# A change to a kernel

A Trainium2 kernel in Tile for eight cores. Each change is traced through the code before it is run; then its result is given, and at the end why.

## The inputs

From the reference program:

~~~python
D_MODEL = 1024
BATCH = 1
SEQ = 2048
DEPTH = 1
CHUNK = 64
D_MIX = 2 * D_MODEL
D_MLSTM = D_MIX // 2
D_CONV = D_MIX - D_MLSTM
N_HEADS = 4
HEAD_DIM = D_MLSTM // N_HEADS
CONV_WIDTH = 31
D_IN_PROJ = 5 * D_MLSTM + 2 * N_HEADS + 3 * D_CONV
EPS = 1e-6
M_INIT = -1e30
kernel_name = "hybrid_mlstm_conformer_conv_block"
_first_inputs = setup_float32
_narrow_inputs = setup_float32
_drawn_inputs = setup_float32
def setup_float32(seed: int = 0) -> dict:
    key = jax.random.key(0)
    ks = jax.random.split(key, 12)
    f32 = jnp.float32
    x = jax.random.normal(ks[0], (BATCH, SEQ, D_MODEL), f32)
    norm_g = 1.0 + 0.02 * jax.random.normal(ks[1], (DEPTH, D_MODEL), f32)
    w_in = jax.random.normal(ks[2], (DEPTH, D_MODEL, D_IN_PROJ), f32) * D_MODEL ** -0.5
    i_bias = 0.1 * jax.random.normal(ks[3], (DEPTH, N_HEADS), f32)
    f_bias = (jnp.linspace(3.0, 6.0, N_HEADS, dtype=f32)[None, :]
              + 0.1 * jax.random.normal(ks[4], (DEPTH, N_HEADS), f32))
    b_gates = jnp.concatenate([i_bias, f_bias], axis=-1)
    mh_norm_g = 1.0 + 0.02 * jax.random.normal(ks[5], (DEPTH, D_MLSTM), f32)
    conv_w = jax.random.normal(ks[6], (DEPTH, CONV_WIDTH, D_CONV), f32) * CONV_WIDTH ** -0.5
    conv_b = 0.02 * jax.random.normal(ks[7], (DEPTH, D_CONV), f32)
    conv_ln_g = 1.0 + 0.02 * jax.random.normal(ks[8], (DEPTH, D_CONV), f32)
    conv_ln_b = 0.02 * jax.random.normal(ks[9], (DEPTH, D_CONV), f32)
    w_out = jax.random.normal(ks[10], (DEPTH, D_MIX, D_MODEL), f32) * D_MIX ** -0.5
    final_norm_g = 1.0 + 0.02 * jax.random.normal(ks[11], (D_MODEL,), f32)
    return {"x": x, "norm_g": norm_g, "w_in": w_in, "b_gates": b_gates,
            "mh_norm_g": mh_norm_g, "conv_w": conv_w, "conv_b": conv_b,
            "conv_ln_g": conv_ln_g, "conv_ln_b": conv_ln_b, "w_out": w_out,
            "final_norm_g": final_norm_g}
def setup_float32(seed=0):
    import zlib
    import numpy as np
    out = dict(_first_inputs(seed))
    spreads = {}
    factors = {'norm_g': 2.764,
     'mh_norm_g': 7.209,
     'conv_b': 6.48,
     'conv_ln_g': 8.0,
     'conv_ln_b': 8.0,
     'final_norm_g': 2.828}
    for name, (base, spread) in spreads.items():
        noise = np.random.default_rng([zlib.crc32(name.encode()), seed]).standard_normal(out[name].shape)
        drawn = base * np.exp(spread * noise) if base else spread * noise
        out[name] = __import__('jax').numpy.asarray(drawn.astype(out[name].dtype))
    for name, factor in factors.items():
        out[name] = (out[name] * factor).astype(out[name].dtype)
    return out
def setup_float32(seed=0):
    out = dict(_narrow_inputs(seed))
    wider = {'mh_norm_g': 3.92, 'conv_ln_g': 5.44, 'conv_ln_b': 5.17, 'final_norm_g': 3.18}
    for name, times in wider.items():
        mean = out[name].mean()
        out[name] = (mean + times * (out[name] - mean)).astype(out[name].dtype)
    return out
def setup_float32(seed=0):
    import zlib
    import numpy as np
    out = dict(_drawn_inputs(seed))
    spreads = {}
    factors = {}
    for name, (base, spread) in spreads.items():
        noise = np.random.default_rng([zlib.crc32(name.encode()), seed]).standard_normal(out[name].shape)
        drawn = base * np.exp(spread * noise) if base else spread * noise
        out[name] = __import__('jax').numpy.asarray(drawn.astype(out[name].dtype))
    for name, factor in factors.items():
        out[name] = (out[name] * factor).astype(out[name].dtype)
    return out
def setup_inputs():
    return {k: jnp.asarray(v).astype(jnp.bfloat16) for k, v in setup_float32(0).items()}
~~~

## The kernel

This version passes the check below.

~~~python
import numpy as np
import ml_dtypes
import concourse.bass as bass
import concourse.tile as tile
from concourse import mybir
F32 = mybir.dt.float32
BF = mybir.dt.bfloat16
ACT = mybir.ActivationFunctionType
ALU = mybir.AluOpType
AX = mybir.AxisListType
GROUPS = [list(range(8))]
EPS = 1e-6
HC = ("core_a", "core_b")
def input_shard_spec():
    return {
        "conv_w": (None, None, HC),
        "conv_b": (None, HC),
        "conv_ln_g": (None, HC),
        "conv_ln_b": (None, HC),
        "mh_norm_g": (None, HC),
    }
def _const_tables():
    s = np.arange(128)
    idn = np.eye(128, dtype=np.float32)
    tri = (s[:, None] <= s[None, :]).astype(np.float32)
    neg = np.where(s[:, None] <= s[None, :], 0.0, -1e30).astype(np.float32)
    anti = np.zeros((128, 32), np.float32)
    for l in range(31):
        anti[30 - l, l] = 1.0
    mk = np.zeros((128, 16), np.float32)
    mk[s, s // 8] = 0.5
    f = np.concatenate([idn, tri, neg], 1)
    b = np.concatenate([idn, anti, mk], 1).astype(ml_dtypes.bfloat16)
    return f, b
def kernel(tc, ins, outs):
    nc = tc.nc
    pid = nc.partition_id()
    head = pid // 2
    half = pid % 2
    out = outs[0]
    x = ins["x"][0]
    win = ins["w_in"][0].rearrange("(k p) n -> p k n", p=128)
    wout_d = ins["w_out"][0].rearrange("(k p) n -> p k n", p=128)
    from contextlib import ExitStack
    with ExitStack() as es:
        P = es.enter_context(tc.tile_pool(name="main", bufs=1))
        XP = es.enter_context(tc.tile_pool(name="xp", bufs=2))
        WK = es.enter_context(tc.tile_pool(name="wk", bufs=2))
        SM = es.enter_context(tc.tile_pool(name="sm", bufs=1))
        PS = es.enter_context(tc.tile_pool(name="ps", bufs=8, space=bass.MemoryType.PSUM))
        DR = es.enter_context(tc.tile_pool(name="dr", bufs=1, space=bass.MemoryType.DRAM))
        def ps(shape, dt=F32):
            t = PS.tile([128, 512] if dt == F32 else [128, 1024], dt, tag="ps", name="ps")
            if len(shape) == 2:
                return t[:shape[0], :shape[1]]
            n = shape[1] * shape[2]
            return t[:shape[0], :n].rearrange("p (a b) -> p a b", b=shape[2])
        es.enter_context(tc.manual_schedule(engines={mybir.EngineType.PE, mybir.EngineType.DVE, mybir.EngineType.Activation, mybir.EngineType.Pool}))
        tf, tb = _const_tables()
        t_f = nc.inline_tensor(tf, name="ctabf")
        t_b = nc.inline_tensor(tb, name="ctabb")
        t_half = nc.inline_tensor(np.array([[0.0] * 128, [1.0] * 128], np.float32), name="chalf")
        def allgather(o, i, pat):
            with tc.collective(replica_groups=GROUPS, shared_outs=[o], sems=1) as cc:
                inc = cc.remote_dma_broadcast_einops(o, i, remote_sem=cc.sems[0], repeat=pat)
                cc.wait_inc(cc.sems[0], inc, acquire=[o])
        def alltoall(o, pairs, pat="R p S t -> S p R t"):
            with tc.collective(replica_groups=GROUPS, shared_outs=[o], sems=1) as cc:
                inc = 0
                for oo, ii in pairs:
                    inc += cc.remote_dma_broadcast_einops(oo, ii, remote_sem=cc.sems[0], rearrange=pat)
                cc.wait_inc(cc.sems[0], inc, acquire=[o])
        def rsqrt(o, i, n, p=128):
            nc.gpsimd.tensor_tensor(out=o, in0=i, in1=mhalf[:p, :n], op=ALU.pow)
        warm = P.tile([128, 512], BF, name="warm", tag="t_ct")
        nc.vector.memset(warm[:], 0.0)
        def warmup(n):
            pz = ps([128, 512])
            for i in range(n):
                nc.tensor.matmul(pz, warm[:, 0:128], warm[:], start=i == 0, stop=i == n - 1)
        warmup(12)
        onesf = P.tile([128, 128], F32, name="onesf")
        nc.vector.memset(onesf[:], 1.0)
        mhalf = SM.tile([128, 16], F32, name="mhalf")
        nc.vector.memset(mhalf[:], -0.5)
        va = P.tile([128, 8, 257], BF, name="va")
        nc.vector.memset(va[:, :, 256:257], 1.0)
        Z = SM.tile([128, 2, 48], BF, name="Z")
        nc.vector.memset(Z[:], 0.0)
        Pex = SM.tile([128, 9], F32, name="Pex")
        nc.vector.memset(Pex[:, 0:1], 0.0)
        cwn = SM.tile([31, 256], BF, name="cwn")
        nc.scalar.dma_start(cwn[:], ins["conv_w"][0])
        cB = P.tile([128, 176], BF, name="cB")
        nc.scalar.dma_start(cB[:], t_b[:, :])
        idb, anti, mk = cB[:, 0:128], cB[:, 128:160], cB[:, 160:176]
        gb = P.tile([128, 1024], BF, name="gb", tag="t_gb")
        nc.scalar.dma_start(gb[:], ins["norm_g"][0:1, :].partition_broadcast(128))
        xall = P.tile([128, 8, 1024], BF, name="xall", tag="xog")
        def xload(c):
            nc.sync.dma_start(xall[:, c, :], x[bass.ds(half * 1024 + c * 128, 128), :])
        wv = P.tile([128, 8, 261], BF, name="wv", tag="t_wv")
        nc.gpsimd.dma_start(wv[:, :, 256:261], win[:, :, bass.ds(head + 5120, 5)])
        xload(0)
        xload(1)
        xload(2)
        nc.sync.dma_start(wv[:, :, 0:256], win[:, :, bass.ds(head * 256 + 2048, 256)])
        xload(3)
        for c in range(4, 8):
            xload(c)
        xh = P.tile([32, 1024], BF, name="xh")
        nc.sync.dma_start(xh[:], x[bass.ds(half * 992, 32), :])
        hf = SM.tile([128, 1], F32, name="hf")
        nc.gpsimd.dma_start(hf[:], t_half[bass.ds(half, 1), :].rearrange("o p -> p o"))
        bgn = SM.tile([128, 2], BF, name="bgn")
        bgsrc = ins["b_gates"][0:1, :]
        nc.gpsimd.dma_start(bgn[:, 0:1], bgsrc[:, bass.ds(head, 1)].partition_broadcast(128))
        nc.gpsimd.dma_start(bgn[:, 1:2], bgsrc[:, bass.ds(head + 4, 1)].partition_broadcast(128))
        wall = P.tile([128, 4, 8, 256], BF, name="wall", tag="wog")
        def wload(i, off):
            w = wall[:, i] if i < 4 else P.tile([128, 8, 256], BF, name="w5", tag="t_w5")
            nc.sync.dma_start(w[:, :, :], win[:, :, bass.ds(head * 256 + off, 256)])
            return w
        pw = ps([128, 2, 32], BF)
        for m in range(2):
            nc.tensor.transpose(pw[:, m, 0:31], cwn[:, m * 128:(m + 1) * 128], anti[0:31, 0:31])
        uT = P.tile([128, 8, 1056], BF, name="uT")
        rs = SM.tile([128, 9, 2], F32, name="rs")
        G = SM.tile([128, 8, 2], F32, name="G")
        xs = [(xall[:, c, :], 128, 32 + 128 * c) for c in range(8)] + [(xh[:], 32, 0)]
        xns = {}
        def xg(i):
            xt, n, _ = xs[i]
            xns[i] = XP.tile([128, 1024], BF, name="xn", tag="xn", bufs=3)
            nc.vector.tensor_tensor(xns[i][:n, :], xt[:n, :], gb[:n, :], ALU.mult)
        def sq(i):
            xt, n, _ = xs[i]
            junk = XP.tile([128, 1024], BF, name="junk", tag="junk")
            nc.scalar.activation(junk[:n, :], xt[:n, :], ACT.Square, scale=1.0 / 32, accum_out=rs[:n, i, 0:1])
        def eps(i):
            n = xs[i][1]
            nc.vector.tensor_scalar(rs[:n, i, 0:1], rs[:n, i, 0:1], EPS, None, ALU.add)
            rsqrt(rs[:n, i, 1:2], rs[:n, i, 0:1], 1, n)
        def xn_(i):
            n = xs[i][1]
            nc.vector.tensor_scalar(xns[i][:n, :], xns[i][:n, :], rs[:n, i, 1:2], None, ALU.mult)
        def xT(i):
            _, n, col = xs[i]
            pa, pb = ps([128, 5, n], BF), ps([128, 3, n], BF)
            for k in range(8):
                nc.tensor.transpose(pa[:, k, :] if k < 5 else pb[:, k - 5, :], xns[i][:n, k * 128:(k + 1) * 128], idb[:n, :n])
            nc.vector.tensor_copy(uT[:, 0:5, col:col + n], pa)
            nc.scalar.copy(uT[:, 5:8, col:col + n], pb)
        def vproj(c):
            pv = ps([128, 261])
            for k in range(8):
                nc.tensor.matmul(pv, uT[:, k, 32 + 128 * c:160 + 128 * c], wv[:, k, :], start=k == 0, stop=k == 7)
            nc.scalar.copy(va[:, c, 0:256], pv[:, 0:256])
            nc.scalar.copy(G[:, c, :], pv[:, 256:261:4])
        warmup(4)
        xg(0)
        sq(0)
        xg(1)
        sq(1)
        eps(0)
        nc.vector.tensor_copy(Z[:, :, 8:39], pw[:, :, 0:31])
        xn_(0)
        eps(1)
        zdr = DR.tile([256, 48], BF, name="zdr")
        nc.scalar.dma_start(zdr[:].rearrange("(m p) k -> p m k", p=128), Z[:])
        wpad = P.tile([128, 16, 40], BF, name="wpad", tag="t_D")
        zv = zdr[:].rearrange("(g c) k -> c g k", c=16)
        for p_ in range(8):
            nc.sync.dma_start(wpad[p_::8, :, :], zv[:, :, 8 - p_:48 - p_])
        for c in range(9):
            if c:
                xn_(c)
            if c + 2 < 9:
                sq(c + 2)
                xg(c + 2)
            xT(c)
            if c < 2:
                warmup(3 - c)
            if c + 2 < 9:
                eps(c + 2)
            if c:
                vproj(c - 1)
        wg = wload(0, 6152)
        wa = wload(1, 5128)
        cF = P.tile([128, 384], F32, name="cF")
        nc.sync.dma_start(cF[:], t_f[:, :])
        idf, tri, neg = cF[:, 0:128], cF[:, 128:256], cF[:, 256:384]
        wk = wload(2, 1024)
        Wb = P.tile([128, 16, 40, 16], BF, name="Wb", tag="t_wb")
        for g in range(16):
            nc.gpsimd.tensor_tensor(
                out=Wb[:, g, :, :],
                in0=wpad[:, g, :].unsqueeze(2).to_broadcast([128, 40, 16]),
                in1=mk.unsqueeze(1).to_broadcast([128, 40, 16]), op=ALU.mult)
        def projT(w, m, n0, nn):
            p = ps([128, nn])
            for k in range(8):
                nc.tensor.matmul(p, w[:, k, m * 128:(m + 1) * 128], uT[:, k, n0:n0 + nn], start=k == 0, stop=k == 7)
            return p
        nc.vector.tensor_tensor(G[:], G[:], bgn[:].unsqueeze(1).to_broadcast([128, 8, 2]), ALU.add)
        Gi, Gf = G[:, :, 0], G[:, :, 1]
        e1 = SM.tile([128, 8], F32, name="e1")
        nc.scalar.activation(e1[:], Gf, ACT.Abs)
        nc.scalar.activation(e1[:], e1[:], ACT.Exp, scale=-1.0)
        nc.scalar.activation(e1[:], e1[:], ACT.Ln, bias=1.0)
        lf = SM.tile([128, 8], F32, name="lf")
        nc.vector.scalar_tensor_tensor(lf[:], Gf, 0.0, e1[:], ALU.min, ALU.subtract)
        nc.vector.tensor_tensor_scan(Pex[:, 1:9], onesf[:, 0:8], lf[:], 0.0, ALU.mult, ALU.add)
        ct = P.tile([128, 2, 8, 132], BF, name="ct", tag="t_ct")
        cg = P.tile([128, 16, 132], BF, name="cg", tag="t_cg")
        def glu(m, n):
            pg = projT(wg, m, 352 * n, 352)
            th = WK.tile([128, 512], BF, name="th", tag="th", bufs=3)
            nc.scalar.activation(th[:, 0:352], pg, ACT.Tanh, scale=0.5)
            pa = projT(wa, m, 352 * n, 352)
            nc.vector.scalar_tensor_tensor(
                ct[:, m, :, 44 * n:44 * n + 44].rearrange("c p j -> c j p"),
                th[:, 0:352].rearrange("c (j p) -> c j p", p=8), 1.0,
                pa.rearrange("c (j p) -> c j p", p=8), ALU.add, ALU.mult)
            if n == 0:
                nc.vector.tensor_scalar(ct[:, m, :, 0:4], ct[:, m, :, 0:4], hf[:], None, ALU.mult)
            if n == 2:
                for g in range(8 * m, 8 * m + 8):
                    nc.sync.dma_start(cg[:, g, :], ct[16 * (g % 8):16 * (g % 8) + 16, g // 8, :, :])
        glu(0, 0)
        pF = ps([128, 9])
        nc.tensor.matmul(pF, onesf[:], Pex[:], start=True, stop=False)
        nc.tensor.matmul(pF[:, 0:8], tri, lf[:], start=False, stop=True)
        Fs = SM.tile([128, 9], F32, name="Fs")
        nc.vector.tensor_copy(Fs[:], pF)
        ap_ = SM.tile([128, 8], F32, name="ap_")
        nc.vector.tensor_tensor(ap_[:], Gi, Fs[:, 0:8], ALU.subtract)
        glu(0, 1)
        pA = ps([8, 128])
        nc.tensor.transpose(pA, ap_[:], idf)
        aT = SM.tile([8, 128], F32, name="aT")
        nc.vector.tensor_copy(aT[:], pA)
        adr = DR.tile([8, 128], F32, name="adr")
        glu(0, 2)
        nc.scalar.dma_start(adr[:], aT[:])
        wq = wload(3, 0)
        wzc = wload(4, 7176)
        glu(1, 0)
        glu(1, 1)
        ar = P.tile([128, 1024], F32, name="ar", tag="t_ar")
        nc.scalar.dma_start(ar[:], adr[:].rearrange("(o c) t -> o (c t)", o=1).partition_broadcast(128))
        glu(1, 2)
        hm1 = SM.tile([128, 1], F32, name="hm1")
        nc.vector.tensor_scalar(hm1[:], hf[:], -1.0, 1e30, ALU.add, ALU.mult)
        cb = SM.tile([128, 256], BF, name="cb")
        nc.sync.dma_start(cb[:], ins["conv_b"][0:1, :].partition_broadcast(128))
        woz = P.tile([128, 8, 512], BF, name="woz")
        nc.sync.dma_start(woz[:, :, 0:256], win[:, :, bass.ds(head * 256 + 3072, 256)])
        nc.sync.dma_start(woz[:, :, 256:512], win[:, :, bass.ds(head * 256 + 4096, 256)])
        prm = SM.tile([128, 3, 2], BF, name="prm")
        for i, k in enumerate(("conv_ln_g", "conv_ln_b", "mh_norm_g")):
            nc.sync.dma_start(prm[:, i, :], ins[k][0].rearrange("(k p) -> p k", p=128))
        wo = P.tile([128, 16, 1024], BF, name="wout")
        for i in (2, 3, 0, 1):
            nc.sync.dma_start(wo[:, 4 * i:4 * i + 4, :], wout_d[:, 4 * i:4 * i + 4, :])
        fgb = P.tile([128, 1024], BF, name="fgb", tag="t_gb")
        nc.sync.dma_start(fgb[:], ins["final_norm_g"].rearrange("(o d) -> o d", o=1).partition_broadcast(128))
        kT = P.tile([128, 2, 1024], BF, name="kT")
        kn = P.tile([128, 8, 256], BF, name="kn", tag="t_kn")
        kw1 = P.tile([128, 8, 256], BF, name="kw1", tag="t_kw")
        cm = P.tile([128, 1024], F32, name="cm", tag="t_cm")
        nml = SM.tile([128, 1], F32, name="nml")
        w1 = SM.tile([128, 8], F32, name="w1")
        for n in range(2):
            for m in range(2):
                p = projT(wk, m, 32 + 512 * n, 512)
                if m == 0:
                    nc.scalar.activation(kT[:, m, 512 * n:512 * n + 512], p, ACT.Copy, scale=1.0 / 16)
                else:
                    nc.vector.tensor_scalar(kT[:, m, 512 * n:512 * n + 512], p, 1.0 / 16, None, ALU.mult)
            if n == 0:
                nc.vector.tensor_tensor_scan(cm[:], ar[:], ar[:], -1e30, ALU.max, ALU.max)
                nc.vector.tensor_scalar(nml[:], cm[:, 1023:1024], -1.0, None, ALU.mult)
                nc.scalar.activation(w1[:], ap_[:], ACT.Exp, bias=nml[:])
        lng2 = SM.tile([128, 2, 2], F32, name="lng2")
        nc.vector.tensor_scalar(lng2[:], prm[:, 0:2, :], 0.5, None, ALU.mult)
        lng4 = SM.tile([128, 2, 2], F32, name="lng4")
        nc.vector.tensor_scalar(lng4[:], prm[:, 0:2, :], 0.25, None, ALU.mult)
        mhg = SM.tile([128, 2], F32, name="mhg")
        nc.vector.tensor_scalar(mhg[:], prm[:, 2, :], 0.5, None, ALU.mult)
        def kt(c):
            pk = ps([128, 2, 128], BF)
            for d in range(2):
                nc.tensor.transpose(pk[:, d, :], kT[:, d, c * 128:(c + 1) * 128], idb)
            nc.scalar.copy(kn[:, c, :], pk)
            nc.vector.tensor_scalar(kw1[:, c, :], kn[:, c, :], w1[:, c:c + 1], None, ALU.mult)
        y = P.tile([128, 8, 256], BF, name="y", tag="t_y")
        for b in range(4):
            p = ps([128, 512])
            for gi in range(4):
                g = 4 * b + gi
                for s in range(5):
                    nc.tensor.matmul(
                        p[:, gi * 128:(gi + 1) * 128], cg[:, g, 4 - s:132 - s],
                        Wb[:, g, 8 * s:8 * s + 8, :].rearrange("p q c -> p (q c)"),
                        start=s == 0, stop=s == 4)
            for gi in range(4):
                g = 4 * b + gi
                nc.vector.tensor_tensor(
                    y[:, :, 16 * g:16 * g + 16],
                    p[:, gi * 128:(gi + 1) * 128].rearrange("j (q c) -> j q c", q=8),
                    cb[:, 16 * g:16 * g + 16].unsqueeze(1).to_broadcast([128, 8, 16]), ALU.add)
            kt(2 * b)
            kt(2 * b + 1)
        st = SM.tile([128, 8, 2], F32, name="st")
        bss = SM.tile([128, 8, 6], F32, name="bss")
        for q in range(8):
            nc.vector.bn_stats(bss[:, q, :], y[:, q, :])
        for q in range(8):
            nc.vector.bn_aggr(st[:, q, :], bss[:, q, :])
        sta = SM.tile([128, 4, 2, 16], F32, name="sta")
        allgather(sta[:].rearrange("p h a f -> p (h a) f"), st[:].rearrange("p q f -> p (q f)"), "R p f -> S p R f")
        qT = P.tile([128, 2, 1024], BF, name="qT")
        def qproj(m, n):
            p = projT(wq, m, 32 + 512 * n, 512)
            nc.scalar.copy(qT[:, m, 512 * n:512 * n + 512], p)
        qproj(0, 0)
        Cx = P.tile([128, 516], BF, name="Cx")
        for d in range(2):
            pC = ps([128, 257])
            for c in range(8):
                nc.tensor.matmul(pC, kw1[:, c, d * 128:(d + 1) * 128], va[:, c, :], start=c == 0, stop=c == 7)
            nc.vector.tensor_copy(Cx[:, d * 257:(d + 1) * 257], pC)
        nc.vector.tensor_tensor(Cx[:, 514:516].bitcast(F32), cm[:, 1023:1024], Fs[:, 8:9], ALU.add)
        Cr8 = P.tile([128, 8, 516], BF, name="Cr8", tag="xog")
        allgather(Cr8[:], Cx[:], "R p f -> S p R f")
        Cr = P.tile([128, 516], BF, name="Cr")
        nc.sync.dma_start(Cr[:].unsqueeze(1), Cr8[:, bass.ds(head * 2, 1), :])
        qproj(1, 0)
        qproj(0, 1)
        qproj(1, 1)
        sel = SM.tile([128, 4, 16], F32, name="sel")
        nc.vector.tensor_tensor(sel[:], sta[:, :, 1, :], sta[:, :, 0, :], ALU.subtract)
        nc.vector.scalar_tensor_tensor(sel[:], sel[:], hf[:], sta[:, :, 0, :], ALU.mult, ALU.add)
        sv = sel[:].rearrange("p h (q f) -> p f q h", f=2)
        mv = SM.tile([128, 2, 8], F32, name="mv")
        nc.vector.tensor_reduce(mv[:, 0, :], sv[:, 0], AX.X, ALU.add)
        nc.vector.tensor_scalar(mv[:, 0, :], mv[:, 0, :], 0.25, None, ALU.mult)
        dm = SM.tile([128, 8, 4], F32, name="dm")
        nc.vector.tensor_tensor(dm[:], sv[:, 0], mv[:, 0, :].unsqueeze(2).to_broadcast([128, 8, 4]), ALU.subtract)
        nc.vector.tensor_tensor(dm[:], dm[:], dm[:], ALU.mult)
        nc.vector.tensor_tensor(dm[:], dm[:], sv[:, 1], ALU.add)
        nc.vector.tensor_reduce(mv[:, 1, :], dm[:], AX.X, ALU.add)
        nc.vector.tensor_scalar(mv[:, 1, :], mv[:, 1, :], 0.25, EPS, ALU.mult, ALU.add)
        lr = SM.tile([128, 8], F32, name="lr")
        rsqrt(lr[:], mv[:, 1, :], 8)
        late = P.tile([128, 4, 2, 1024], BF, name="late", tag="wog")
        szc = late[:, 0]
        yn = late[:, 1].rearrange("p a (b c) -> p (a b) c", c=256)
        cT = late[:, 2]
        rc = late[:, 3].rearrange("p m (P R t) -> p m P R t", P=2, R=8)
        cTs = cT.rearrange("p m (P S t) -> p m P S t", P=2, S=8)
        def zcproj(m, n):
            p = projT(wzc, m, 32 + 512 * n, 512)
            th = WK.tile([128, 512], BF, name="th", tag="th", bufs=3)
            nc.scalar.activation(th[:], p, ACT.Tanh, scale=0.5)
            nc.vector.scalar_tensor_tensor(szc[:, m, 512 * n:512 * n + 512], th[:], 1.0, p, ALU.add, ALU.mult)
        def silu_m(m):
            pq = ps([128, 8, 128], BF)
            for q in range(8):
                nc.tensor.transpose(pq[:, q, :], yn[:, q, m * 128:(m + 1) * 128], idb)
            pt = pq.rearrange("p q j -> p j q")
            tv = WK.tile([128, 1024], BF, name="tv", bufs=1)
            th2 = WK.tile([128, 1024], BF, name="th2", bufs=1)
            nc.scalar.activation(th2[:].rearrange("p (j q) -> p j q", q=8), pt, ACT.Tanh, scale=lng2[:, 0, m:m + 1], bias=lng2[:, 1, m:m + 1])
            nc.vector.tensor_scalar(tv[:].rearrange("p (j q) -> p j q", q=8), pt, lng4[:, 0, m:m + 1], lng4[:, 1, m:m + 1], ALU.mult, ALU.add)
            nc.vector.tensor_tensor(tv[:], tv[:], szc[:, m, :], ALU.mult)
            nc.vector.tensor_scalar(th2[:], th2[:], 1.0, None, ALU.add)
            nc.vector.tensor_tensor(cT[:, m, :], th2[:], tv[:], ALU.mult)
        zcproj(0, 0)
        for q in range(8):
            nc.vector.tensor_scalar(yn[:, q, :], y[:, q, :], mv[:, 0, q:q + 1], lr[:, q:q + 1], ALU.subtract, ALU.mult)
        Mcb = SM.tile([128, 9], F32, name="Mcb")
        nc.vector.scalar_tensor_tensor(Mcb[:, 0:1], Cr[:, 514:516].bitcast(F32), hf[:], hm1[:], ALU.mult, ALU.add)
        nc.vector.tensor_scalar(cm[:], cm[:], Mcb[:, 0:1], None, ALU.max)
        nc.vector.tensor_copy(Mcb[:, 1:9], cm[:].rearrange("p (c t) -> p c t", t=128)[:, :, 127])
        w2 = SM.tile([128, 8], F32, name="w2")
        nc.vector.tensor_tensor(w2[:], ap_[:], Mcb[:, 1:9], ALU.subtract)
        so = SM.tile([128, 8], F32, name="so")
        nc.vector.tensor_tensor(so[:], Mcb[:, 0:8], Mcb[:, 1:9], ALU.subtract)
        zcproj(0, 1)
        nc.scalar.activation(w2[:], w2[:], ACT.Exp)
        nc.scalar.activation(so[:], so[:], ACT.Exp)
        rb = P.tile([128, 8, 128], BF, name="rb", tag="t_rb")
        cmv = cm[:].rearrange("p (c t) -> p c t", t=128)
        for c in range(8):
            nc.scalar.activation(rb[:, c, :], cmv[:, c, :], ACT.Exp, scale=-1.0, bias=Mcb[:, c:c + 1])
        nm = P.tile([128, 8, 128], F32, name="nm", tag="t_ar")
        nc.vector.scalar_tensor_tensor(nm[:], cmv, -1.0, neg.unsqueeze(1).to_broadcast([128, 8, 128]), ALU.mult, ALU.add)
        D = P.tile([128, 8, 128], BF, name="D", tag="t_D")
        silu_m(0)
        kw2 = P.tile([128, 8, 256], BF, name="kw2")
        for c in range(7):
            nc.vector.tensor_scalar(kw2[:, c, :], kn[:, c, :], w2[:, c:c + 1], None, ALU.mult)
        Cf = P.tile([128, 2, 257], F32, name="Cf")
        Cb = P.tile([128, 8, 2, 257], BF, name="Cb", tag="xog")
        nc.vector.tensor_scalar(Cf[:].rearrange("p a b -> p (a b)"), Cr[:, 0:514], hf[:], None, ALU.mult)
        nc.scalar.copy(Cb[:, 0], Cf[:])
        zcproj(1, 0)
        for c in range(8):
            nc.scalar.activation(D[:, c, :], nm[:, c, :], ACT.Exp, bias=ap_[:, c:c + 1])
        zcproj(1, 1)
        qs = P.tile([128, 2, 1024], BF, name="qs", tag="t_kw")
        wT = P.tile([128, 8, 128], BF, name="wT")
        for h4 in range(2):
            p = ps([128, 4, 128])
            for ci in range(4):
                c = 4 * h4 + ci
                for d in range(2):
                    nc.tensor.matmul(p[:, ci, :], kT[:, d, c * 128:(c + 1) * 128], qT[:, d, c * 128:(c + 1) * 128], start=d == 0, stop=d == 1)
            nc.vector.tensor_tensor(wT[:, 4 * h4:4 * h4 + 4, :], D[:, 4 * h4:4 * h4 + 4, :], p, ALU.mult)
        silu_m(1)
        pM = ps([128, 8])
        for c in range(8):
            nc.tensor.transpose(pM[:, c:c + 1], cm[0:1, c * 128:(c + 1) * 128], idf[0:1, 0:1])
        em = SM.tile([128, 8], F32, name="em")
        def rec(c):
            for d in range(2):
                pC = ps([128, 257])
                nc.tensor.matmul(pC, kw2[:, c, d * 128:(d + 1) * 128], va[:, c, :], start=True, stop=True)
                nc.vector.scalar_tensor_tensor(Cf[:, d, :], Cf[:, d, :], so[:, c:c + 1], pC, ALU.mult, ALU.add)
            nc.scalar.copy(Cb[:, c + 1], Cf[:])
        ssq = SM.tile([128, 8], F32, name="ssqh")
        Dn = SM.tile([128, 8], F32, name="Dn")
        fac = SM.tile([128, 8], F32, name="fac")
        hmTt = P.tile([128, 2, 2, 8, 64], BF, name="hmTt", tag="t_cm")
        hmT = [hmTt[:, i] for i in range(2)]
        rh = [P.tile([128, 2, 8, 64], BF, name=f"rh{i}") for i in range(2)]
        thos, szs, hzs = {}, {}, {}
        def oz(c):
            p = ps([128, 512])
            for k in range(8):
                nc.tensor.matmul(p, uT[:, k, 32 + 128 * c:160 + 128 * c], woz[:, k, :], start=k == 0, stop=k == 7)
            tho = thos[c] = WK.tile([128, 512], BF, name="tho", tag="th", bufs=3)
            nc.scalar.activation(tho[:], p, ACT.Tanh, scale=0.5)
            sz = szs[c] = WK.tile([128, 256], BF, name="sz", bufs=3)
            nc.vector.scalar_tensor_tensor(sz[:], tho[:, 256:512], 1.0, p[:, 256:512], ALU.add, ALU.mult)
        def num(c):
            tho, sz = thos[c], szs[c]
            pn = ps([128, 257])
            nc.tensor.matmul(pn, wT[:, c, :], va[:, c, :], start=True, stop=False)
            for d in range(2):
                nc.tensor.matmul(pn, qs[:, d, c * 128:(c + 1) * 128], Cb[:, c, d, :], start=False, stop=d == 1)
            n_ = WK.tile([128, 256], BF, name="n_")
            nc.vector.scalar_tensor_tensor(n_[:], tho[:, 0:256], 1.0, pn[:, 0:256], ALU.add, ALU.mult)
            jk = WK.tile([128, 256], BF, name="jk")
            nc.scalar.activation(jk[:], n_[:], ACT.Square, scale=1.0 / 16, accum_out=ssq[:, c:c + 1])
            sl = slice(c, c + 1)
            nc.vector.scalar_tensor_tensor(Dn[:, sl], pn[:, 256:257], pn[:, 256:257], em[:, sl], ALU.mult, ALU.max)
            nc.vector.scalar_tensor_tensor(ssq[:, sl], Dn[:, sl], 4 * EPS, ssq[:, sl], ALU.mult, ALU.add)
            rsqrt(fac[:, sl], ssq[:, sl], 1)
            hz = hzs[c] = WK.tile([128, 256], BF, name="hz")
            nc.vector.scalar_tensor_tensor(hz[:], n_[:], fac[:, sl], sz[:], ALU.mult, ALU.mult)
        def tr(c):
            hz = hzs[c]
            pt = ps([128, 2, 128], BF)
            for d in range(2):
                nc.tensor.transpose(pt[:, d, :], hz[:, d * 128:(d + 1) * 128], idb)
            hv = hmT[c // 4].rearrange("p d (c s) t -> p d c (s t)", s=2)
            nc.scalar.activation(hv[:, 0, c % 4, :], pt[:, 0, :], ACT.Copy, scale=mhg[:, 0:1])
            nc.scalar.activation(hv[:, 1, c % 4, :], pt[:, 1, :], ACT.Copy, scale=mhg[:, 1:2])
        def send(pi):
            alltoall(rh[pi][:], [(rh[pi][:, d], hmT[pi][:, d]) for d in range(2)])
        pp = {}
        def op_conv(pi):
            for nh in range(2):
                pp[pi, nh] = ps([128, 512])
                for kt in range(8):
                    l = rc[:, kt % 2, pi, 2 * (kt // 2):2 * (kt // 2) + 2, :].rearrange("p a t -> p (a t)")
                    nc.tensor.matmul(pp[pi, nh], l, wo[:, 8 + kt, nh * 512:(nh + 1) * 512], start=kt == 0, stop=False)
        def op_hm(pi):
            xr = xrt[:, pi]
            yf = P.tile([128, 1024], F32, name=f"yf{pi}", tag=("t_ct", "t_cg")[pi])
            s2 = SM.tile([128, 4], F32, name=f"s2{pi}")
            jk2 = XP.tile([128, 1024], BF, name="jk2", tag="junk")
            for nh in range(2):
                cs = slice(nh * 512, (nh + 1) * 512)
                for kt in range(8):
                    l = rh[pi][:, kt % 2, 2 * (kt // 2):2 * (kt // 2) + 2, :].rearrange("p a t -> p (a t)")
                    nc.tensor.matmul(pp[pi, nh], l, wo[:, kt, cs], start=False, stop=kt == 7)
                nc.vector.tensor_tensor(yf[:, cs], pp[pi, nh], xr[:, cs], ALU.add)
                nc.scalar.activation(jk2[:, cs], yf[:, cs], ACT.Square, scale=1.0 / 32, accum_out=s2[:, nh:nh + 1])
            nc.vector.scalar_tensor_tensor(s2[:, 2:3], s2[:, 0:1], EPS, s2[:, 1:2], ALU.add, ALU.add)
            rsqrt(s2[:, 3:4], s2[:, 2:3], 1)
            yo = P.tile([128, 1024], BF, name=f"yo{pi}", tag=("t_rb", "t_D")[pi])
            nc.vector.scalar_tensor_tensor(yo[:], yf[:], s2[:, 3:4], fgb[:], ALU.mult, ALU.mult)
            return yo
        og = [P.tile([128, 8, 1024], BF, name=f"og{i}", tag=("xog", "t_wb")[i]) for i in range(2)]
        def gather(pi, yo):
            allgather(og[pi][:], yo[:], "R p d -> S p R d")
            for a in range(2):
                r0 = a * 1024 + pi * 512
                nc.sync.dma_start(
                    out[0, r0:r0 + 512, :].rearrange("(R i) d -> i R d", R=8),
                    og[pi][64 * a:64 * a + 64, :, :])
        alltoall(late[:, 3], [(rc[:, m, pi], cTs[:, m, pi]) for m in range(2) for pi in range(2)])
        rec(0)
        oz(0)
        nc.vector.tensor_tensor(em[:], Fs[:, 0:8], pM, ALU.add)
        nc.scalar.activation(em[:], em[:], ACT.Exp, scale=-2.0)
        rec(1)
        for d in range(2):
            nc.vector.tensor_tensor(qs[:, d, :], qT[:, d, :], rb[:].rearrange("p c t -> p (c t)"), ALU.mult)
        oz(1)
        rec(2)
        num(0)
        xrt = P.tile([128, 2, 1024], BF, name="xrt", tag="t_kn")
        for pi in range(2):
            for a in range(2):
                nc.sync.dma_start(xrt[64 * a:64 * a + 64, pi, :], x[bass.ds(pid * 64 + (a * 1024 + pi * 512), 64), :])
        oz(2)
        rec(3)
        num(1)
        tr(0)
        oz(3)
        rec(4)
        num(2)
        tr(1)
        oz(4)
        rec(5)
        num(3)
        tr(2)
        oz(5)
        rec(6)
        num(4)
        tr(3)
        send(0)
        oz(6)
        num(5)
        tr(4)
        oz(7)
        num(6)
        tr(5)
        num(7)
        op_conv(0)
        tr(6)
        tr(7)
        send(1)
        y0 = op_hm(0)
        gather(0, y0)
        op_conv(1)
        y1 = op_hm(1)
        gather(1, y1)
~~~

## The check

Each version is built for the chip and then run in the instruction-level simulator with its race detector on. The run must end, and the outputs must be finite and agree with the reference within bounds. A version can fail by a data race, a semaphore race, a deadlock, NaN or inf, wrong values, a read of memory that it has not written, or a refusal by the build. The simulator fills memory that was never written with NaN and refuses most reads of bytes that still belong to an earlier tile. Tile gives a tile its slot at its first write; tiles of one tag take their slots in the order in which the code first writes them, while other ready work may be reordered; a deadlock over slots is found when the kernel is built. The race detector takes semaphore waits and drains, with what follows from them, as order. Queue order serves between TensorE's matmuls and transposes, except in the row-tile case below; on another engine it does not order a compute instruction's write after an earlier compute instruction's read, whatever the distance. It also counts as data races, when nothing orders them, two engines on one PSUM bank and 32-partition quadrant, reads included; two matmuls from different row tiles of one tiling mode into one bank and quadrant; and two Pool instructions in which different Q7 cores both read or both write the same 16 partitions, the cores being counted from each operand's start partition. A wait on an engine's compute instruction covers its earlier compute instructions. Most reads of SBUF or PSUM bytes last written under another tensor's name are refused, padding included.

## Change 1, to the kernel above

~~~diff
--- before.py
+++ after.py
@@ -316,15 +316,22 @@
         bss = SM.tile([128, 8, 6], F32, name="bss")
         for q in range(8):
             nc.vector.bn_stats(bss[:, q, :], y[:, q, :])
+        late = P.tile([128, 4, 2, 1024], BF, name="late", tag="wog")
+        szc = late[:, 0]
+        yn = late[:, 1].rearrange("p a (b c) -> p (a b) c", c=256)
+        cT = late[:, 2]
+        rc = late[:, 3].rearrange("p m (P R t) -> p m P R t", P=2, R=8)
+        cTs = cT.rearrange("p m (P S t) -> p m P S t", P=2, S=8)
+        def zcproj(m, n):
+            p = projT(wzc, m, 32 + 512 * n, 512)
+            th = WK.tile([128, 512], BF, name="th", tag="th", bufs=3)
+            nc.scalar.activation(th[:], p, ACT.Tanh, scale=0.5)
+            return lambda: nc.vector.scalar_tensor_tensor(szc[:, m, 512 * n:512 * n + 512], th[:], 1.0, p, ALU.add, ALU.mult)
+        z00 = zcproj(0, 0)
         for q in range(8):
             nc.vector.bn_aggr(st[:, q, :], bss[:, q, :])
         sta = SM.tile([128, 4, 2, 16], F32, name="sta")
         allgather(sta[:].rearrange("p h a f -> p (h a) f"), st[:].rearrange("p q f -> p (q f)"), "R p f -> S p R f")
-        qT = P.tile([128, 2, 1024], BF, name="qT")
-        def qproj(m, n):
-            p = projT(wq, m, 32 + 512 * n, 512)
-            nc.scalar.copy(qT[:, m, 512 * n:512 * n + 512], p)
-        qproj(0, 0)
         Cx = P.tile([128, 516], BF, name="Cx")
         for d in range(2):
             pC = ps([128, 257])
@@ -336,9 +343,7 @@
         allgather(Cr8[:], Cx[:], "R p f -> S p R f")
         Cr = P.tile([128, 516], BF, name="Cr")
         nc.sync.dma_start(Cr[:].unsqueeze(1), Cr8[:, bass.ds(head * 2, 1), :])
-        qproj(1, 0)
-        qproj(0, 1)
-        qproj(1, 1)
+        z00()
         sel = SM.tile([128, 4, 16], F32, name="sel")
         nc.vector.tensor_tensor(sel[:], sta[:, :, 1, :], sta[:, :, 0, :], ALU.subtract)
         nc.vector.scalar_tensor_tensor(sel[:], sel[:], hf[:], sta[:, :, 0, :], ALU.mult, ALU.add)
@@ -354,17 +359,16 @@
         nc.vector.tensor_scalar(mv[:, 1, :], mv[:, 1, :], 0.25, EPS, ALU.mult, ALU.add)
         lr = SM.tile([128, 8], F32, name="lr")
         rsqrt(lr[:], mv[:, 1, :], 8)
-        late = P.tile([128, 4, 2, 1024], BF, name="late", tag="wog")
-        szc = late[:, 0]
-        yn = late[:, 1].rearrange("p a (b c) -> p (a b) c", c=256)
-        cT = late[:, 2]
-        rc = late[:, 3].rearrange("p m (P R t) -> p m P R t", P=2, R=8)
-        cTs = cT.rearrange("p m (P S t) -> p m P S t", P=2, S=8)
-        def zcproj(m, n):
-            p = projT(wzc, m, 32 + 512 * n, 512)
-            th = WK.tile([128, 512], BF, name="th", tag="th", bufs=3)
-            nc.scalar.activation(th[:], p, ACT.Tanh, scale=0.5)
-            nc.vector.scalar_tensor_tensor(szc[:, m, 512 * n:512 * n + 512], th[:], 1.0, p, ALU.add, ALU.mult)
+        zcproj(0, 1)()
+        z10 = zcproj(1, 0)
+        for q in range(8):
+            nc.vector.tensor_scalar(yn[:, q, :], y[:, q, :], mv[:, 0, q:q + 1], lr[:, q:q + 1], ALU.subtract, ALU.mult)
+        z10()
+        zcproj(1, 1)()
+        qT = P.tile([128, 2, 1024], BF, name="qT")
+        def qproj(m, n):
+            p = projT(wq, m, 32 + 512 * n, 512)
+            nc.scalar.copy(qT[:, m, 512 * n:512 * n + 512], p)
         def silu_m(m):
             pq = ps([128, 8, 128], BF)
             for q in range(8):
@@ -377,9 +381,7 @@
             nc.vector.tensor_tensor(tv[:], tv[:], szc[:, m, :], ALU.mult)
             nc.vector.tensor_scalar(th2[:], th2[:], 1.0, None, ALU.add)
             nc.vector.tensor_tensor(cT[:, m, :], th2[:], tv[:], ALU.mult)
-        zcproj(0, 0)
-        for q in range(8):
-            nc.vector.tensor_scalar(yn[:, q, :], y[:, q, :], mv[:, 0, q:q + 1], lr[:, q:q + 1], ALU.subtract, ALU.mult)
+        qproj(0, 0)
         Mcb = SM.tile([128, 9], F32, name="Mcb")
         nc.vector.scalar_tensor_tensor(Mcb[:, 0:1], Cr[:, 514:516].bitcast(F32), hf[:], hm1[:], ALU.mult, ALU.add)
         nc.vector.tensor_scalar(cm[:], cm[:], Mcb[:, 0:1], None, ALU.max)
@@ -388,28 +390,29 @@
         nc.vector.tensor_tensor(w2[:], ap_[:], Mcb[:, 1:9], ALU.subtract)
         so = SM.tile([128, 8], F32, name="so")
         nc.vector.tensor_tensor(so[:], Mcb[:, 0:8], Mcb[:, 1:9], ALU.subtract)
-        zcproj(0, 1)
         nc.scalar.activation(w2[:], w2[:], ACT.Exp)
         nc.scalar.activation(so[:], so[:], ACT.Exp)
-        rb = P.tile([128, 8, 128], BF, name="rb", tag="t_rb")
+        kw2 = P.tile([128, 8, 256], BF, name="kw2")
+        for c in range(7):
+            nc.gpsimd.tensor_scalar(kw2[:, c, :], kn[:, c, :], w2[:, c:c + 1], None, ALU.mult)
+        silu_m(0)
         cmv = cm[:].rearrange("p (c t) -> p c t", t=128)
-        for c in range(8):
-            nc.scalar.activation(rb[:, c, :], cmv[:, c, :], ACT.Exp, scale=-1.0, bias=Mcb[:, c:c + 1])
         nm = P.tile([128, 8, 128], F32, name="nm", tag="t_ar")
         nc.vector.scalar_tensor_tensor(nm[:], cmv, -1.0, neg.unsqueeze(1).to_broadcast([128, 8, 128]), ALU.mult, ALU.add)
+        qproj(1, 0)
         D = P.tile([128, 8, 128], BF, name="D", tag="t_D")
-        silu_m(0)
-        kw2 = P.tile([128, 8, 256], BF, name="kw2")
-        for c in range(7):
-            nc.vector.tensor_scalar(kw2[:, c, :], kn[:, c, :], w2[:, c:c + 1], None, ALU.mult)
+        for c in range(8):
+            nc.scalar.activation(D[:, c, :], nm[:, c, :], ACT.Exp, bias=ap_[:, c:c + 1])
+        silu_m(1)
+        qproj(0, 1)
         Cf = P.tile([128, 2, 257], F32, name="Cf")
         Cb = P.tile([128, 8, 2, 257], BF, name="Cb", tag="xog")
         nc.vector.tensor_scalar(Cf[:].rearrange("p a b -> p (a b)"), Cr[:, 0:514], hf[:], None, ALU.mult)
         nc.scalar.copy(Cb[:, 0], Cf[:])
-        zcproj(1, 0)
+        rb = P.tile([128, 8, 128], BF, name="rb", tag="t_rb")
         for c in range(8):
-            nc.scalar.activation(D[:, c, :], nm[:, c, :], ACT.Exp, bias=ap_[:, c:c + 1])
-        zcproj(1, 1)
+            nc.scalar.activation(rb[:, c, :], cmv[:, c, :], ACT.Exp, scale=-1.0, bias=Mcb[:, c:c + 1])
+        qproj(1, 1)
         qs = P.tile([128, 2, 1024], BF, name="qs", tag="t_kw")
         wT = P.tile([128, 8, 128], BF, name="wT")
         for h4 in range(2):
@@ -419,11 +422,12 @@
                 for d in range(2):
                     nc.tensor.matmul(p[:, ci, :], kT[:, d, c * 128:(c + 1) * 128], qT[:, d, c * 128:(c + 1) * 128], start=d == 0, stop=d == 1)
             nc.vector.tensor_tensor(wT[:, 4 * h4:4 * h4 + 4, :], D[:, 4 * h4:4 * h4 + 4, :], p, ALU.mult)
-        silu_m(1)
         pM = ps([128, 8])
         for c in range(8):
             nc.tensor.transpose(pM[:, c:c + 1], cm[0:1, c * 128:(c + 1) * 128], idf[0:1, 0:1])
         em = SM.tile([128, 8], F32, name="em")
+        nc.vector.tensor_tensor(em[:], Fs[:, 0:8], pM, ALU.add)
+        nc.scalar.activation(em[:], em[:], ACT.Exp, scale=-2.0)
         def rec(c):
             for d in range(2):
                 pC = ps([128, 257])
@@ -506,8 +510,6 @@
         alltoall(late[:, 3], [(rc[:, m, pi], cTs[:, m, pi]) for m in range(2) for pi in range(2)])
         rec(0)
         oz(0)
-        nc.vector.tensor_tensor(em[:], Fs[:, 0:8], pM, ALU.add)
-        nc.scalar.activation(em[:], em[:], ACT.Exp, scale=-2.0)
         rec(1)
         for d in range(2):
             nc.vector.tensor_tensor(qs[:, d, :], qT[:, d, :], rb[:].rearrange("p c t -> p (c t)"), ALU.mult)
~~~

### Trace

1. The diff, hunk by hunk.
   - Hunk 1: `late` (pool `main`, tag `"wog"`, bufs=1), its views and `zcproj` move up to just after `bn_stats`. `zcproj` now returns a lambda that writes `szc`. `z00 = zcproj(0, 0)` is issued there. `qT`, `qproj` and `qproj(0, 0)` leave this place.
   - Hunk 2: `qproj(1, 0)`, `qproj(0, 1)`, `qproj(1, 1)` leave; `z00()` stands in their place.
   - Hunk 3: the remaining `zcproj` calls and the `yn` writes come after `rsqrt(lr...)`; `qT` and `qproj` are defined after them.
   - Hunk 4: `zcproj(0, 0)` and the old `yn` loop become `qproj(0, 0)`.
   - Hunk 5: `kw2` goes to Pool; `silu_m(0)`, `qproj(1, 0)`, the `D` exps, `silu_m(1)`, `qproj(0, 1)`, the `Cf`/`Cb` seed, `rb` and `qproj(1, 1)` are reordered.
   - Hunks 6 and 7: `em` moves up to just after the `pM` transposes.

2. PSUM rotation for the deferred `z00`. The tag `ps` has 8 slots of one bank each. `zcproj(0, 0)` takes one and keeps it until `z00()`. Between them the code first-writes two `pC` tiles of [128, 257] fp32, which is 1028 bytes, within a bank. Their DVE copies to `Cx` stand before `z00()`, so both are freed without it. At most 3 banks are concerned here, so no slot wait closes on itself.

3. The `th` tag has bufs=3. `zcproj(0, 0)` takes one buffer, `zcproj(0, 1)` a second, `zcproj(1, 0)` a third. `zcproj(1, 1)` needs the first again, whose reader is the `z00()` instruction. That reader stands earlier in DVE order, so the rotation alone is harmless, provided `z00()` can run.

4. Can `z00()` run? It is `nc.vector.scalar_tensor_tensor(szc[:, 0, 0:512], th[:], 1.0, p, ...)`. One PSUM input and one SBUF input are legal for VectorE. `szc = late[:, 0]`, and this is the first write to `late`, so here `late` takes its slot. The tag is `"wog"` with bufs=1, and the earlier tile of that tag is `wall = P.tile([128, 4, 8, 256], BF, name="wall", tag="wog")`. Both take 16384 bytes per partition, so there is one slot and it must be released by `wall`.

5. Who still uses `wall`? `w = wall[:, i] if i < 4 else P.tile(... tag="t_w5")`. So `wg` is `wall[:, 0]`, `wa` is `wall[:, 1]`, `wk` is `wall[:, 2]` and `wq = wload(3, 0)` is `wall[:, 3]`. `wzc = wload(4, 7176)` is the separate `w5`, so the `zcproj` matmuls do not touch `wall`. The `glu` readers of `wg` and `wa` and the `kT` loop's readers of `wk` come before hunk 1. The remaining readers of `wall` are the 8 matmuls of each of the four `qproj` calls, through `projT(wq, m, 32 + 512 * n, 512)`. A slot passes to the next tile of a tag only once every accessor of the earlier one is done, so `late` waits for all 32 of those matmuls.

6. Where did those matmuls stand before? In the old order `qproj(0, 0)`, `(1, 0)`, `(0, 1)` and `(1, 1)` were issued before the first `zcproj(0, 0)`. They need `uT`, `wq` and PSUM banks, none of which depends on `late`. So the old `late` obtained its slot after them.

7. Where do they stand now? PE, DVE, Activation and Pool are under `tc.manual_schedule`, so each of them keeps the order of the code. PE order after the convolution is:
   - `zcproj(0, 0)` matmuls
   - 16 `Cx` matmuls
   - `zcproj(0, 1)`, `zcproj(1, 0)`, `zcproj(1, 1)` matmuls
   - `qproj(0, 0)` matmuls
   - 8 `silu_m(0)` transposes
   - `qproj(1, 0)` matmuls
   - 8 `silu_m(1)` transposes
   - `qproj(0, 1)`, `qproj(1, 1)` matmuls.

   DVE order is: `bn_aggr`, the `Cx` copies, `z00()`, the `sel`/`mv`/`dm` work, `zcproj(0, 1)()`, 8 writes of `yn`, `z10()`, and the rest.

8. Could the wait be broken by `qproj(0, 0)` running early? It comes ahead of `silu_m(0)` on PE, so its 8 matmuls can be reached: the `zcproj` outputs need 4 banks, `qproj(0, 0)` one more, and 8 exist. That frees only one of the four groups of `wq` reads. The next group, `qproj(1, 0)`, stands behind `silu_m(0)`.

9. What does `silu_m(0)` wait for? Its first PE instruction is `nc.tensor.transpose(pq[:, 0, :], yn[:, 0, 0:128], idb)`, and `yn = late[:, 1]`. `yn` is written by the DVE loop of hunk 3, which stands after `z00()` on DVE and is itself a write into `late`. So the ring is: `z00()` on DVE waits for `late`'s slot; the slot waits for `qproj(1, 0)` on PE; that stands behind `silu_m(0)`'s transposes on PE; they wait for the `yn` writes; those stand behind `z00()` on DVE. No member of the ring can start first.

10. Could another engine or a freer order break it? The four compute engines are all held to code order, and both queues in the ring (PE and DVE) are among them. Only SP's DMAs may be reordered, and none of them is in the ring. Releasing `wall` slice by slice would not suit a slot of the tag either, since the slot belongs to the whole tile. ACT also stalls: the `th` of `zcproj(1, 1)` waits for `z00()`, as step 3 left open. That is a consequence, not a second cause.

11. The other changes, briefly. `kw2` on Pool reads `kn`, `w2` and writes `kw2`, all in SBUF, so Pool meets no PSUM, and Tile orders it before `rec`. `w2` is written by ACT's exp just before. `em` reads `pM` right after its transposes and `Fs` long since written; moving it frees the `pM` bank sooner. `Cb` on tag `"xog"` still follows the DMA that reads `Cr8`. `D` and `rb` keep their tags, and their inputs `nm`, `cmv`, `ap_` and `Mcb` are written earlier in the code. `qs` on `t_kw` follows the `Cx` matmuls that read `kw1`. None of these fails on paper.

12. Weighing. The slot ring of steps 4 to 9 holds on every schedule, because it uses only the single `"wog"` slot and the fixed orders of PE and DVE. It is met before any numeric effect, and a slot deadlock is found when the kernel is built. The forecast is a deadlock: `late` needs the slot that `wall` holds until the `qproj` matmuls, three groups of which are queued behind work that needs `late`.

Verdict before the run: it deadlocks (chance of passing: 2 in 100).

### Result

The version deadlocked.

~~~text
concourse.bass_interp.DeadlockException: Deadlock detected!
Tile xrt_1218 (needed by I-1219, InstDMACopy from kernel.py::522) is waiting for a slot of tag 't_kn' of pool 'main' (bufs=1); all of that tag's slots are held by kn_673.
Tile late_878 (needed by I-933, InstTensorScalarPtr from kernel.py::329) is waiting for a slot of tag 'wog' of pool 'main' (bufs=1); all of that tag's slots are held by wall_170.
Tile th_989 (needed by I-990, InstActivation from kernel.py::328) is waiting for a slot of tag 'th' (without tag= or offset=, a tile's tag is its name) of pool 'wk' (bufs=3); all of that tag's slots are held by th_888, th_957, th_969.
If the tiles on a line above must be live at the same time, raise bufs= for their tag or give some of them another tag.
Core 0, ins I-935, InstTensorTensor from kernel.py::348 deadlocked waiting for instruction I-933, InstTensorScalarPtr from kernel.py::329 to start in instruction I-935
Core 0, ins I-936, InstTensorScalarPtr from kernel.py::349 deadlocked waiting for instruction I-935, InstTensorTensor from kernel.py::348 to complete in instruction I-936
Core 0, ins I-938, InstTensorReduce from kernel.py::352 deadlocked waiting for instruction I-936, InstTensorScalarPtr from kernel.py::349 to complete in instruction I-938
Core 0, ins I-939, InstTensorScalarPtr from kernel.py::353 deadlocked waiting for instruction I-938, InstTensorReduce from kernel.py::352 to complete in instruction I-939
Core 0, ins I-941, InstTensorTensor from kernel.py::355 deadlocked waiting for instruction I-936, InstTensorScalarPtr from kernel.py::349 to complete in instruction I-941
Core 0, ins I-941, InstTensorTensor from kernel.py::355 deadlocked waiting for instruction I-939, InstTensorScalarPtr from kernel.py::353 to complete in instruction I-941
Core 0, ins I-942, InstTensorTensor from kernel.py::356 deadlocked waiting for instruction I-941, InstTensorTensor from kernel.py::355 to complete in instruction I-942
[cut]
~~~

## Trying a fix

Steps 4 to 9 found this: late_878, first written by I-933 (`z00()`), waits for tag 'wog', held by wall_170. The th_989 and xrt_1218 lines follow from that stall. A repair must take `wq` out of `wall`; tag "t_wv" is idle after `vproj(7)`.

~~~diff
--- before.py
+++ after.py
@@ -119,5 +119,5 @@
         wall = P.tile([128, 4, 8, 256], BF, name="wall", tag="wog")
         def wload(i, off):
-            w = wall[:, i] if i < 4 else P.tile([128, 8, 256], BF, name="w5", tag="t_w5")
+            w = wall[:, i] if i < 3 else P.tile([128, 8, 256], BF, name=f"w{i}", tag=("t_wv", "t_w5")[i - 3])
             nc.sync.dma_start(w[:, :, :], win[:, :, bass.ds(head * 256 + off, 256)])
             return w
~~~

`wall` now has only the readers of `wg`, `wa` and `wk`, all before `z00()` on PE, so `late` gets its slot. The new `wq` takes 4096 of the 4176 bytes of `wv`, so SBUF does not grow, and its load waits for the `vproj` matmuls. What remains is a fault the deadlock hid, chiefly in `kw2` on Pool or the later reordering; each input there is produced earlier in code order. Chance of passing: 90 in 100.

The patched version passed the check.

The run confirms that with `wq` out of `wall` the build finishes and the check passes, race detector included; the patched version was not run on a chip. The patch cures the fault. It gives up a freedom: the load of `wq` now waits for the last `vproj` matmuls, and `wall[:, 3]` lies unused. Splitting `wall` and `late` into a tag per slice is another place to mend, and so is a tag of its own for `late` if SBUF has room for 16384 more bytes per partition. So the try's "must take `wq` out of `wall`" is too strong. Its "before `z00()` on PE" should name the `zcproj(0, 0)` matmuls, since `z00()` itself is a VectorE instruction. The check found no further fault behind the deadlock. No hunk was tested alone.

## Why change 1 failed

The rule, from the check's text and the deadlock message, is that a tile takes its slot at its first write and that the tiles of one tag share its slots; an access still to come through a slice such as `wall[:, 3]` keeps the whole tile alive. `manual_schedule` keeps TensorE and VectorE in code order, so neither can step round the wait. In the kernel before the change, all four `qproj` calls preceded the first write of `late`.

On a chip. The build stops while the instructions are being ordered, so no program exists and nothing reaches a chip.

The trace in hindsight. The forecast was right. Steps 4 to 9 decided it and hold.

Step 3 stated "That reader stands earlier in DVE order, so the rotation alone is harmless, provided `z00()` can run". The proviso failed, as step 10 foresaw. With `z00()` able to run, the patched version passed with the `th` rotation unchanged.

Step 8 concerns `qproj(0, 0)` being reachable on TensorE; the printed part of the message does not show that instruction, and the ring does not need it. Step 11 judged the other changes on paper, and the run of the patched version, which keeps them all, bears it out.

To carry over. When a change moves the first write of a tile that must reuse an earlier tile's slot, or moves the accesses of that earlier tile, list every remaining access to the earlier tile, slices included. Check that none of them is queued behind work that needs the new tile.
